# A change to a kernel

A Trainium2 kernel in Tile. Each change is traced through the code before it is run; then its result is given, and at the end why.

## The inputs

From the reference program:

~~~python
D_MODEL = 1024
BATCH = 1
SEQ = 256
DEPTH = 2
N_MIXERS = 2
N_POOL_GROUPS = 4
POOL_GROUP = D_MODEL // N_POOL_GROUPS
POOL_WINDOWS = (2, 4, 8, 16)
N_HEADS = 16
QK_NOPE = 64
QK_ROPE = 32
V_HEAD = 64
Q_LORA = D_MODEL // 4
KV_LORA = D_MODEL // 8
ROPE_THETA = 10000.0
D_FF = 11 * D_MODEL // 4
Q_BLOCK = 128
EPS = 1e-6
N_MOD = 9
N_POOL_LAYERS = (DEPTH + 1) // 2
N_MLA_LAYERS = DEPTH // 2
ATTN_SCALE = (QK_NOPE + QK_ROPE) ** -0.5
kernel_name = "hybrid_pool_mla_macaron_encoder"
_drawn_inputs = setup_inputs
def setup_inputs(seed: int = 0) -> dict:
    key = jax.random.key(seed)
    ks = jax.random.split(key, 20)
    n = jax.random.normal
    f32 = jnp.float32
    return {
        "x": n(ks[0], (BATCH, SEQ, D_MODEL), f32),
        "c": n(ks[1], (BATCH, D_MODEL), f32),
        "ada_w": n(ks[2], (DEPTH, D_MODEL, N_MOD * D_MODEL), f32) * (0.5 * D_MODEL ** -0.5),
        "ada_b": n(ks[3], (DEPTH, N_MOD * D_MODEL), f32) * 0.01,
        "norm_g": 1.0 + 0.05 * n(ks[4], (DEPTH, 6, D_MODEL), f32),
        "ffn_w_in": n(ks[5], (DEPTH, 2, D_MODEL, 2 * D_FF), f32) * D_MODEL ** -0.5,
        "ffn_w_out": n(ks[6], (DEPTH, 2, D_FF, D_MODEL), f32) * D_FF ** -0.5,
        "pool_w": n(ks[7], (N_POOL_LAYERS, N_POOL_GROUPS, POOL_GROUP, POOL_GROUP), f32) * POOL_GROUP ** -0.5,
        "pool_b": n(ks[8], (N_POOL_LAYERS, N_POOL_GROUPS, POOL_GROUP), f32) * 0.01,
        "pool_scale": 1.0 + 0.05 * n(ks[9], (N_POOL_LAYERS, D_MODEL), f32),
        "mla_w_in": n(ks[10], (N_MLA_LAYERS, D_MODEL, Q_LORA + KV_LORA + QK_ROPE), f32) * D_MODEL ** -0.5,
        "mla_q_norm": 1.0 + 0.05 * n(ks[11], (N_MLA_LAYERS, Q_LORA), f32),
        "mla_kv_norm": 1.0 + 0.05 * n(ks[12], (N_MLA_LAYERS, KV_LORA), f32),
        "mla_w_uq": n(ks[13], (N_MLA_LAYERS, Q_LORA, N_HEADS, QK_NOPE + QK_ROPE), f32) * Q_LORA ** -0.5,
        "mla_w_uk": n(ks[14], (N_MLA_LAYERS, KV_LORA, N_HEADS, QK_NOPE), f32) * KV_LORA ** -0.5,
        "mla_w_uv": n(ks[15], (N_MLA_LAYERS, KV_LORA, N_HEADS, V_HEAD), f32) * KV_LORA ** -0.5,
        "mla_w_o": n(ks[16], (N_MLA_LAYERS, N_HEADS * V_HEAD, D_MODEL), f32) * (N_HEADS * V_HEAD) ** -0.5,
    }
def setup_inputs(seed=0):
    import zlib
    import numpy as np
    out = dict(_drawn_inputs(seed))
    spreads = {}
    factors = {'pool_b': 4.215, 'mla_q_norm': 5.6}
    for name, (base, spread) in spreads.items():
        noise = np.random.default_rng([zlib.crc32(name.encode()), seed]).standard_normal(out[name].shape)
        drawn = base * np.exp(spread * noise) if base else spread * noise
        out[name] = __import__('jax').numpy.asarray(drawn.astype(out[name].dtype))
    for name, factor in factors.items():
        out[name] = (out[name] * factor).astype(out[name].dtype)
    return out
~~~

## The kernel

This version passes the check below. Parts that the changes do not touch are left out, as marked.

~~~python
import math
from contextlib import ExitStack
import numpy as np
import concourse.bass as bass
import concourse.tile as tile
from concourse import mybir
from concourse.masks import make_identity
from concourse._compat import with_exitstack
F32 = mybir.dt.float32
F32R = mybir.dt.float32r
AF = mybir.ActivationFunctionType
ALU = mybir.AluOpType
AX = mybir.AxisListType
P = 128
D = 1024
S = 256
NT = S // P
KD = D // P
# ... lines 19 to 25 left out
GW = D // NG
# ... lines 27 to 32 left out
def kernel_body(
# ... lines 34 to 36 left out
    c_in: bass.AP,
    ada_w: bass.AP,
    ada_b: bass.AP,
    norm_g: bass.AP,
# ... lines 41 to 56 left out
):
    nc = tc.nc
    PSUM = bass.MemoryType.PSUM
    cpool = ctx.enter_context(tc.tile_pool(name="const", bufs=1))
    hlp = ctx.enter_context(tc.tile_pool(name="hl", bufs=N_HL))
    rawp = ctx.enter_context(tc.tile_pool(name="raw", bufs=N_RAW))
    rowp = ctx.enter_context(tc.tile_pool(name="row", bufs=2))
    smallp = ctx.enter_context(tc.tile_pool(name="small", bufs=2))
    statp = ctx.enter_context(tc.tile_pool(name="stat", bufs=4))
    psum = ctx.enter_context(tc.tile_pool(name="psum", bufs=2, space=PSUM))
    def hl_tile(name, dt=F32R):
        return hlp.tile([P, 2048], dt, tag="hl", name=name)
    def raw_tile(name):
        return rawp.tile([P, 2048], F32, tag="raw", name=name)
    def tr_tile(name):
        return psum.tile([P, 512], F32, tag="tr", name=name)
    def acc_tile(t, name):
        return [psum.tile([P, 512], F32, tag=f"acc{t}{hf}", name=f"{name}_{hf}", bufs=1) for hf in range(2)]
    def hT_tile(t, part, name):
        return rowp.tile([P, KD, P], F32R, tag=f"hT{part}{t}", name=name, bufs=1)
    def split(h, lo, src):
        nc.scalar.copy(h, src)
        nc.vector.tensor_sub(lo, src, h.bitcast(F32))
    def mm3(ps, lh, ll, rh, rl, first, last):
        nc.tensor.matmul(ps, lhsT=lh, rhs=rh, start=first, stop=False)
        nc.tensor.matmul(ps, lhsT=lh, rhs=rl, start=False, stop=False)
        nc.tensor.matmul(ps, lhsT=ll, rhs=rh, start=False, stop=last)
    def warm(n, tag, bufs):
        scratch = psum.tile([P, 512], F32, tag=tag, name="warm", bufs=bufs)
        def more(n):
            for _ in range(n):
                nc.tensor.matmul(scratch[:, 0:P], lhsT=ident, rhs=ident, start=True, stop=True)
# ... lines 89 to 95 stand in the diff
    ident = cpool.tile([P, P], F32, name="ident")
    make_identity(nc, ident)
    ones_raw = rowp.tile([P, 512], F32, tag="hs", name="ones_raw", bufs=4)[:, 0:P]
    nc.vector.memset(ones_raw, 1.0)
    ones_r = cpool.tile([P, P], F32R, name="ones")
    nc.vector.tensor_copy(ones_r, ones_raw)
# ... lines 102 to 127 stand in the diff
                ada_b[1:2, :].rearrange("l (r p) -> (l r) p", p=P),
                mla_q_norm.rearrange("l (r p) -> (l r) p", p=P),
                mla_kv_norm.rearrange("l (r p) -> (l r) p", p=P),
            ],
            C_B + 72,
        )
    class Bulk:
        def __init__(self):
            self.tasks = []
            self.loaded = 0
            self.highs = 0
            self.done = 0
            self.fin = []
            self.after = []
        def add(self, key, load, high, low):
            self.tasks.append((key, load, high, low))
        def index(self, key):
            return next((i for i, t in enumerate(self.tasks) if t[0] == key), -1)
        def advance(self):
            while self.loaded < len(self.tasks):
                out = sum(t[3] is not None for t in self.tasks[self.done : self.loaded])
                if out >= N_RAW:
# ... lines 150 to 183 left out
        def until(self, key):
            i = self.index(key)
            while self.done <= i:
                self.step()
# ... lines 188 to 191 left out
        def finish_pe(self, n=99):
            self.after += [f() for f in self.fin[:n]]
            self.fin = self.fin[n:]
        def finish(self, n=99):
            self.finish_pe(n)
            for f in self.after:
                f()
            self.after = []
    bulk = Bulk()
    def split_work(name, st, put, width=2048):
        def high(lo_=0, hi_=width):
            if lo_ == 0:
                st.append(hl_tile(f"{name}H"))
            nc.scalar.copy(st[1][:, lo_:hi_], st[0][:, lo_:hi_])
        put_done = []
        def low(lo_=0, hi_=width, engine=nc.vector):
            if not put_done:
                st.append(hl_tile(f"{name}L"))
            raw, h, lo = st
            engine.tensor_sub(lo[:, lo_:hi_], raw[:, lo_:hi_], h[:, lo_:hi_].bitcast(F32))
            if not put_done:
                put_done.append(put(h, lo))
        return high, low
    mods = {}
    held = {}
    def ada_vector(layer, m, finish, hold=None, prefetch=None):
        st = {}
        wv = ada_w[layer].rearrange("(p k) n -> p k n", k=KD)
        def load(q):
            def go():
                if q == 1 and prefetch is not None:
                    prefetch()
                raw = raw_tile(f"ada{layer}{m}{q}")
                nc.sync.dma_start(
                    raw.rearrange("p (k n) -> p k n", k=2), wv[:, 2 * q : 2 * q + 2, m * D : (m + 1) * D]
                )
                st[q] = raw
            return go
        def compute(q):
            def go(j0=0, j1=2, n0=0, n1=D):
                rv = st[q].rearrange("p (k n) -> p k n", k=2)
                if q == 0 and j0 == 0:
                    st["acc"] = rowp.tile([P, D], F32, tag="acc", name=f"aacc{layer}{m}", bufs=3)
                acc = st["acc"]
                for j in range(j0, j1):
                    ada_step(acc[:, n0:n1], rv[:, j, n0:n1], 2 * q + j)
                if q == 3 and j1 == 2:
                    if hold is None:
                        bulk.fin += finish.parts(acc) if hasattr(finish, "parts") else [lambda: finish(acc)]
                    else:
                        held[hold] = lambda *args: finish(acc, *args)
            return go
        return [(("ada", layer, m, q), load(q), None, compute(q)) for q in range(4)]
    def ada_half(layer, m, hf, accs, pieces=(1, 1)):
        st = {}
        wv = ada_w[layer].rearrange("(p k) n -> p k n", k=KD)
        c0 = m * D + hf * 512
        def load(q):
            def go():
                raw = raw_tile(f"adah{m}{hf}{q}")
                rv = raw.rearrange("p (k n) -> p k n", k=4)
                for k in range(0, 4, 4 // pieces[q]):
                    ks = slice(k, k + 4 // pieces[q])
                    nc.sync.dma_start(rv[:, ks, :], wv[:, 4 * q + ks.start : 4 * q + ks.stop, c0 : c0 + 512])
                st[q] = raw
            return go
        def compute(q):
            def go():
                rv = st.pop(q).rearrange("p (k n) -> p k n", k=4)
                if m not in accs:
                    accs[m] = rowp.tile([P, D], F32, tag="acc", name=f"aacc{layer}{m}", bufs=3)
                acc = accs[m][:, hf * 512 : (hf + 1) * 512]
                for j in range(4):
                    ada_step(acc, rv[:, j, :], 4 * q + j)
                if q == 1:
# ... lines 267 to 272 stand in the diff
        else:
            nc.vector.scalar_tensor_tensor(acc, w, sc[:, k : k + 1], acc, op0=ALU.mult, op1=ALU.add)
    def finish_cols(layer, m, js=range(KD)):
        def go(acc, ps=None):
            ps = tr_tile(f"ps_mod{layer}{m}") if ps is None else ps
            j0, n = js[0], len(js)
            for j in js:
                nc.tensor.matmul(
                    ps[:, j : j + 1],
                    lhsT=acc[:, (j - j0) * P : (j - j0 + 1) * P],
                    rhs=ones[:, 0:1],
                    start=True,
                    stop=True,
                )
            if (layer, m) not in mods:
                mods[layer, m] = cpool.tile([P, KD], F32, name=f"mod{layer}{m}")
            col = mods[layer, m][:, j0 : j0 + n]
            b = C_B + layer * 72 + m * KD + j0
            def after():
                nc.vector.tensor_add(col, ps[:, j0 : j0 + n], cols[:, b : b + n])
                if m % 3 == 1:
                    g = (layer * 6 + 2 * (m // 3)) * KD + j0
                    nc.vector.scalar_tensor_tensor(col, col, 1.0, cols[:, g : g + n], op0=ALU.add, op1=ALU.mult)
            return after
        return go
    def finish_turned(layer, m):
        def parts(acc):
            def part(hf):
                ps = tr_tile(f"ps_turn{layer}{m}{hf}")
                for j in range(4):
                    c0 = (hf * 4 + j) * P
                    nc.tensor.transpose(ps[:, j * P : (j + 1) * P], acc[:, c0 : c0 + P], ident)
                if hf == 0:
                    mods[layer, m] = cpool.tile([P, KD], F32, name=f"mod{layer}{m}")
                col = mods[layer, m]
                def after():
                    nc.vector.reduce_sum(col[:, hf * 4 : hf * 4 + 4], ps.rearrange("p (j q) -> p j q", j=4), axis=AX.X)
                    if hf == 1:
                        b = C_B + layer * 72 + m * KD
                        nc.vector.tensor_add(col, col, cols[:, b : b + KD])
                        if m % 3 == 1:
                            g = (layer * 6 + 2 * (m // 3)) * KD
                            nc.vector.scalar_tensor_tensor(
                                col, col, 1.0, cols[:, g : g + KD], op0=ALU.add, op1=ALU.mult
                            )
                return after
# ... lines 319 to 321 left out
        finish.parts = parts
        return finish
    def shift_scale(layer, sub, held_ones=()):
        pieces = []
        for m in (3 * sub, 3 * sub + 1):
            hold = m in held_ones
            pieces += ada_vector(layer, m, (finish_cols if hold else finish_turned)(layer, m), (layer, m) if hold else None)
        return pieces
    def reduce_held(layer, m, *bank):
        return held.pop((layer, m))(*bank)
    def gate(layer, sub, hold=None, in_parts=True):
        m = 3 * sub + 2
        rows = []
        def prefetch():
            for hf in range(2):
                for ap in (
                    ada_b[layer : layer + 1, m * D + hf * 512 : m * D + (hf + 1) * 512],
                    norm_g[layer, 2 * sub + 1 : 2 * sub + 2, hf * 512 : (hf + 1) * 512],
                ):
                    r = rowp.tile([P, 512], F32, tag="bc", name="bc", bufs=4)
                    nc.sync.dma_start(r, ap.to_broadcast([P, 512]))
                    rows.append(r)
        def half(acc, dst, hf, ps, halves=None, staged=None):
            sl = slice(hf * 512, (hf + 1) * 512)
# ... lines 346 to 348 left out
            else:
                for i, part in enumerate(halves):
                    nc.tensor.matmul(ps, lhsT=ones_r, rhs=part, start=i == 0, stop=i == 1)
            if staged is not None:
                staged.append(lambda: nc.scalar.copy(dst[:, sl], ps))
            def after():
                nc.vector.tensor_add(dst[:, sl], ps if staged is None else dst[:, sl], rows[2 * hf])
                nc.vector.scalar_tensor_tensor(
                    dst[:, sl], dst[:, sl], 1.0, rows[2 * hf + 1], op0=ALU.add, op1=ALU.mult
                )
            return after
        def row_tile():
            mods[layer, m] = rowp.tile([P, D], F32, tag="G", name=f"G{layer}{sub}", bufs=1)
            return mods[layer, m]
        def finish(acc, banks, staged=None):
            dst = row_tile()
            afters = [half(acc, dst, hf, banks[hf], staged=staged) for hf in range(2)]
            def after(halves):
                for hf in halves:
                    afters[hf]()
            return after
        def parts(acc):
            st = []
            def part(hf):
                if hf == 0:
                    st.append(row_tile())
                return half(acc, st[0], hf, tr_tile(f"ps_row{layer}{m}{hf}"), splits[hf])
            splits = [None, None]
            for hf in range(2) if in_parts else ():
                pair = [rowp.tile([P, 512], F32R, tag="hs", name=f"row{x}", bufs=4) for x in "HL"]
# ... lines 379 to 381 left out
        finish.parts = parts
        return ada_vector(layer, m, finish, hold, prefetch)
    def rstd(ss, k):
        ms = statp.tile([P, 1], F32, tag="ms", name="ms")
        nc.vector.scalar_tensor_tensor(ms, ss[:, 0:1], float(k * EPS), ss[:, 1:2], op0=ALU.add, op1=ALU.add)
        r = statp.tile([P, 1], F32, tag="r", name="r")
        nc.gpsimd.tensor_tensor(r, ms, mhalf, op=ALU.pow)
        return r
    def sumsq_half(ss, src, hf, scale):
        junk = rowp.tile([P, 512], mybir.dt.bfloat16, tag="junk", name="junk", bufs=1)
        nc.scalar.activation(
            junk, src, AF.Square, scale=scale, accum_out=ss[:, hf : hf + 1]
# ... lines 394 to 396 left out
        for hf in range(2):
            sumsq_half(ss, y[hf], hf, (1.0 / 32.0) / weight)
        return ss
    def post_norm(t, y, weight, G, early=(0, 1), ss=None):
        tmp = rowp.tile([P, D], F32, tag="xr", name=f"tmp{t}")
# ... lines 402 to 404 left out
        r = rstd(ss, 1.0 / (weight * weight))
# ... lines 406 to 408 left out
    def post_add(t, y, norm, G, last=False):
        r, tmp, early = norm
        s2 = None if last else statp.tile([P, 2], F32, tag="ss", name="s2")
        for hf in range(2):
            sl = slice(hf * 512, (hf + 1) * 512)
            if hf in early:
                nc.vector.scalar_tensor_tensor(xt[t][:, sl], tmp[:, sl], r, xt[t][:, sl], op0=ALU.mult, op1=ALU.add)
            else:
                nc.vector.scalar_tensor_tensor(tmp[:, sl], y[hf], r, G[:, sl], op0=ALU.mult, op1=ALU.mult)
                nc.vector.tensor_add(xt[t][:, sl], xt[t][:, sl], tmp[:, sl])
            if last:
                nc.sync.dma_start(out[0, t * P : (t + 1) * P, sl], xt[t][:, sl])
            else:
                sumsq_half(s2, xt[t][:, sl], hf, 1.0 / 32.0)
# ... lines 423 to 425 left out
    def pre_xr(t, s2):
        return pre_scale(t, rstd(s2, 1.0))
    def pre_scale(t, r):
        xr = rowp.tile([P, D], F32, tag="xr", name=f"xr{t}")
        nc.scalar.activation(xr[:, 0:512], xt[t][:, 0:512], AF.Copy, scale=r)
        nc.vector.tensor_scalar(xr[:, 512:1024], xt[t][:, 512:1024], r, None, op0=ALU.mult)
        return xr
    def turn_half(t, hf, xr, ps=None):
        ps = tr_tile(f"ps_h{t}{hf}") if ps is None else ps
        for j in range(4):
            kk = hf * 4 + j
            nc.tensor.transpose(ps[:, j * P : (j + 1) * P], xr[:, kk * P : (kk + 1) * P], ident)
        return ps
    def mod_half(t, hf, ps, hT, layer, sub, on_act):
        A, B = mods[layer, 3 * sub + 1], mods[layer, 3 * sub]
        hh, hl = hT
        pv = ps.rearrange("p (j q) -> p j q", j=4)
        h = rowp.tile([P, 512], F32, tag="hs", name=f"hs{t}{hf}", bufs=4)
        hv = h.rearrange("p (j q) -> p j q", j=4)
        bsl = slice(hf * 4, hf * 4 + 4)
        if on_act:
            for j in range(4):
                kk = hf * 4 + j
                nc.scalar.activation(
                    hv[:, j, :], pv[:, j, :], AF.Identity, bias=B[:, kk : kk + 1], scale=A[:, kk : kk + 1]
                )
        else:
            for j in range(4):
                kk = hf * 4 + j
                nc.vector.tensor_scalar(
                    hv[:, j, :], pv[:, j, :], A[:, kk : kk + 1], B[:, kk : kk + 1], op0=ALU.mult, op1=ALU.add
                )
        def high():
            if on_act:
                nc.vector.tensor_copy(hh[:, bsl, :], hv)
            else:
                nc.scalar.copy(hh[:, bsl, :], hv)
        def low():
            nc.vector.tensor_sub(hl[:, bsl, :], hv, hh[:, bsl, :].bitcast(F32))
        return high, low, h
# ... lines 466 to 468 left out
    def pre(t, xr, layer, sub, mid=nop, banks=(None, None)):
        hT = new_hT(t)
        h0, l0, _ = mod_half(t, 0, turn_half(t, 0, xr, banks[0]), hT, layer, sub, True)
        h1, l1, _ = mod_half(t, 1, turn_half(t, 1, xr, banks[1]), hT, layer, sub, False)
# ... lines 473 to 477 left out
        return hT
    class FFN:
# ... lines 480 to 484 left out
        def load_in(self, raw, c, q):
            wi = ffn_w_in[self.layer, self.fi].rearrange("(k p) (u n) -> p k u n", p=P, u=2)
            rv = raw.rearrange("p (k u n) -> p k u n", k=4, u=2)
            for u in range(2):
                nc.sync.dma_start(rv[:, :, u, :], wi[:, 4 * q : 4 * q + 4, u, c * CW : (c + 1) * CW])
        def task_in(self, c, q):
            st = []
            def load():
                raw = raw_tile(f"wi{c}{q}")
                self.load_in(raw, c, q)
                st.append(raw)
            def put(h, lo):
                self.wi[c, q] = (h.rearrange("p (k n) -> p k n", k=4), lo.rearrange("p (k n) -> p k n", k=4))
            return (("wi", self.layer, self.fi, c, q), load, *split_work(f"wi{c}{q}", st, put))
        def task_in_whole(self, c, q):
            def load():
                raw = hl_tile(f"wi{c}{q}", F32)
                self.load_in(raw, c, q)
                self.wi[c, q] = raw.rearrange("p (k n) -> p k n", k=4)
            return (("wi", self.layer, self.fi, c, q), load, None, None)
        def task_out(self, c):
            wo = ffn_w_out[self.layer, self.fi].rearrange("(a p) d -> p a d", p=P)
            st = []
            def load():
                raw = raw_tile(f"wo{c}")
                nc.sync.dma_start(raw.rearrange("p (a d) -> p a d", a=2), wo[:, 2 * c : 2 * c + 2, :])
                st.append(raw)
            def put(h, lo):
                self.wo[c] = (h.rearrange("p (a d) -> p a d", a=2), lo.rearrange("p (a d) -> p a d", a=2))
            return (("wo", self.layer, self.fi, c), load, *split_work(f"wo{c}", st, put))
        def plan(self, ada, first_chunk=0, extra_out=None, last=NCH - 1):
            ada = list(ada)
            slots = list(range(max(2, first_chunk - 1), last))
            per = {c: len(ada) * (i + 1) // len(slots) - len(ada) * i // len(slots) for i, c in enumerate(slots)}
            seq = []
            take = lambda n: [ada.pop(0) for _ in range(min(n, len(ada)))]
            if extra_out is not None:
                seq += [self.task_out(extra_out)]
            for c in range(first_chunk, NCH):
                if c == 2:
                    seq += [self.task_out(1)]
                seq += [self.task_in(c, 0), self.task_in(c, 1)]
# ... lines 527 to 534 left out
        def need_in(self, c, q):
            bulk.until(("wi", self.layer, self.fi, c, q))
        def high_in(self, c, q):
            bulk.high(("wi", self.layer, self.fi, c, q))
        def high_out(self, c):
            bulk.high(("wo", self.layer, self.fi, c))
        def need_out(self, c):
            bulk.until(("wo", self.layer, self.fi, c))
        def mm_in(self, ps, c, t, hT, ks):
            hh, hl = hT
            for k in ks:
                wh, wl = self.wi[c, k // 4]
                mm3(ps, hh[:, k, :], hl[:, k, :], wh[:, k % 4, :], wl[:, k % 4, :], k == 0, k == KD - 1)
        def act(self, ps, c, t):
            sil = smallp.tile([P, CW], F32, tag="sil", name=f"sil{c}{t}")
            nc.scalar.activation(sil, ps[:, 0:CW], AF.Silu)
# ... lines 551 to 553 left out
        def inn(self, c, t, hT, mid=nop):
            ps = psum.tile([P, 512], F32, tag="in", name=f"in{c}{t}")
            self.mm_in(ps, c, t, hT, range(4))
            mid()
            self.mm_in(ps, c, t, hT, range(4, KD))
# ... lines 559 to 568 left out
        def outt(self, c, t, mid=nop):
# ... lines 570 to 574 left out
            parts = [
# ... lines 576 to 619 left out
        def head_first(self, hT, h0, halves):
# ... lines 621 to 691 left out
        def body(self, c0, hT, c1=NCH - 2):
# ... lines 693 to 695 left out
        def tail(self, hT, post0, pre0, after, next_weights, nxt=None, between=nop, between2=(nop, nop), silu_done=nop):
# ... lines 697 to 718 left out
            xr = after(s2)
# ... lines 720 to 730 left out
    def pool_task():
        st = []
        def load():
            raw = raw_tile("pw")
            nc.sync.dma_start(
                raw.rearrange("p (k n) -> p k n", n=GW), pool_w[0].rearrange("g (a p) n -> p (g a) n", p=P)
            )
            st.append(raw)
# ... lines 739 to 753 left out
        for hf in range(2):
# ... lines 755 to 767 left out
        for hf in range(2):
# ... lines 769 to 789 left out
        for hf in halves:
# ... lines 791 to 794 left out
    def mla_tasks():
        wv = mla_w_in.rearrange("(k p) n -> p k n", p=P)
        n_in = 4 * WIN_COLS
        def add(key, fill, width, put):
            st = []
            def load():
                raw = raw_tile(key)
                fill(raw)
                st.append(raw)
            bulk.add((key,), load, *split_work(key, st, put, width))
        for q in range(2):
            add(
                f"mwi{q}",
                lambda raw, q=q: nc.sync.dma_start(
                    raw[:, :n_in].rearrange("p (k n) -> p k n", k=4), wv[:, 4 * q : 4 * q + 4, :]
# ... lines 810 to 819 left out
        def fill_ukv(raw):
            nc.sync.dma_start(raw[:, 0:1024], mla_w_uk)
            nc.sync.dma_start(raw[:, 1024:2048], mla_w_uv)
        add("mukv", fill_ukv, 2048, lambda h, lo: mla.__setitem__("ukv", (h, lo)))
        for q in range(2):
            add(
                f"muq{q}",
                lambda raw, q=q: nc.sync.dma_start(raw, mla_w_uq[q * P : (q + 1) * P, :]),
# ... lines 828 to 831 left out
        for q in range(4):
            add(
                f"mwo{q}",
                lambda raw, q=q: nc.sync.dma_start(
                    raw.rearrange("p (j d) -> p j d", j=2), wov[:, 2 * q : 2 * q + 2, :]
# ... lines 837 to 842 left out
    def mla_consts():
        mla["ktab"] = cpool.tile([P, NT, 64], F32, name="ktabs")
# ... lines 845 to 849 left out
    def mla_latents(t, hT, mid=nop):
        hh, hl = hT
        ps = psum.tile([P, 512], F32, tag="in", name=f"lat{t}")
        for k in range(KD):
# ... lines 854 to 856 left out
            mm3(ps[:, :WIN_COLS], hh[:, k, :], hl[:, k, :], wh[:, k % 4, :], wl[:, k % 4, :], k == 0, k == KD - 1)
        return ps
    def mla_latents_sq(t, ps):
        junk = rowp.tile([P, 512], mybir.dt.bfloat16, tag="junk", name="junk", bufs=1)
        ss = statp.tile([P, 2], F32, tag="ss", name="ss")
        nc.scalar.activation(junk[:, :QL], ps[:, :QL], AF.Square, scale=QL**-0.5, accum_out=ss[:, 0:1])
        nc.scalar.activation(junk[:, :KVL], ps[:, QL : QL + KVL], AF.Square, scale=KVL**-0.5, accum_out=ss[:, 1:2])
        cn = rowp.tile([P, 512], F32, tag="hs", name=f"cn{t}", bufs=4)
        kr = statp.tile([P, 64], F32, tag="kr", name="kr", bufs=2)
# ... lines 866 to 872 left out
    def mla_latents_norm(t, ps, ss, cn):
# ... lines 874 to 877 left out
        def scale():
            nc.vector.tensor_scalar(cn[:, :QL], ps[:, :QL], r[:, 0:1], None, op0=ALU.mult)
            nc.scalar.activation(cn[:, QL : QL + KVL], ps[:, QL : QL + KVL], AF.Copy, scale=r[:, 1:2])
        return scale
    def mla_latT(t, cn):
        if t == 0:
            lats = [rowp.tile([P, D], F32R, tag="acc", name=f"latT{i}", bufs=3) for i in range(2)]
            mla["latT"] = lats
        lq, lk = mla["latT"]
        ts = slice(t * P, (t + 1) * P)
# ... lines 888 to 891 left out
        pt = tr_tile(f"ps_lat{t}")
        for j in (2, 3, 0, 1):
            nc.tensor.transpose(pt[:, j * P : (j + 1) * P], cn[:, j * P : (j + 1) * P], ident)
        cs = rowp.tile([P, 512], F32, tag="hs", name=f"cs{t}", bufs=4)
        nc.vector.tensor_mul(
            cs[:, : 3 * P].rearrange("p (j q) -> p j q", j=3),
            pt[:, : 3 * P].rearrange("p (j q) -> p j q", j=3),
            cols[:, C_Q : C_Q + 3].unsqueeze(2).to_broadcast([P, 3, P]),
# ... lines 900 to 904 left out
    def mla_values(t):
        ckh, ckl = mla["ck"]
        uh, ul = mla["ukv"]
        ts = slice(t * P, (t + 1) * P)
        v = rowp.tile([P, D], F32, tag=f"hTH{t}", name=f"v{t}", bufs=1)
# ... lines 910 to 912 left out
        for hf in range(2):
            sl = slice(hf * 512, (hf + 1) * 512)
            wsl = slice(1024 + hf * 512, 1024 + (hf + 1) * 512)
# ... lines 916 to 918 left out
            copies.append(lambda put=put, sl=sl, ps=ps: put(v[:, sl], ps))
# ... lines 920 to 923 left out
    def mla_heads(during_act, during):
# ... lines 925 to 927 left out
        kt = [
            rowp.tile([P, KD, P], F32R, tag=f"hTL{s}", name=f"kT{s}", bufs=1)
# ... lines 930 to 933 left out
        def rotary_keys(s):
            for x, kr_x in enumerate(mla["kr"]):
                nc.vector.tensor_copy(kt[s][64:128, 0, x, :], kr_x[64:128, :].bitcast(F32))
                nc.scalar.copy(kt[s][0:64, 1, x, :], kr_x[0:64, :].bitcast(F32))
        oTh = hl_tile("oTH").rearrange("p (j q) -> p j q", j=KD)
        oTl = hl_tile("oTL").rearrange("p (j q) -> p j q", j=KD)
        mla["o"] = (oTh, oTl)
        accs = {}
        st = {}
        LATE = HEADS - 3
        def att(i, h):
            if i not in accs:
                accs[i] = acc_tile(i, f"att{i}")
            return accs[i][h % 2]
        def pe_k(h):
            pr = h // 2
            ps = tr_tile(f"ps_k{pr}")
            wsl = slice(pr * P, (pr + 1) * P)
            mm3(ps[:, :S], uh[:, wsl], ul[:, wsl], ckh, ckl, True, True)
            st["k", pr] = ps
        def k_high(h):
            pr, s = h // 2, (h // 2) % 2
            for o in range(2):
                b = slice(o * 64, o * 64 + 64)
                nc.scalar.copy(kt[s][b, o, 0, :], st["k", pr][b, :S])
        def k_low(h):
            pr, s = h // 2, (h // 2) % 2
            ps = st.pop(("k", pr))
            for o in range(2):
                b = slice(o * 64, o * 64 + 64)
                nc.vector.tensor_sub(kt[s][b, o, 1, :], ps[b, :S], kt[s][b, o, 0, :].bitcast(F32))
        def pe_q(h):
            ps = tr_tile(f"ps_q{h}")
            wsl = slice(h * P, (h + 1) * P)
# ... lines 968 to 975 left out
        def q_high(h):
            qh = smallp.tile([P, S], F32R, tag="gH", name=f"qh{h}", bufs=3)
            nc.scalar.copy(qh, st["q", h])
            st["qh", h] = qh
        def q_low(h):
            ql = smallp.tile([P, S], F32R, tag="gL", name=f"ql{h}", bufs=3)
            nc.vector.tensor_sub(ql, st["q", h], st["qh", h].bitcast(F32))
            st["q", h] = (st.pop(("qh", h)), ql)
        def pe_s(h):
            s = (h // 2) % 2
            qh, ql = st.pop(("q", h))
            ps = psum.tile([P, 512], F32, tag="in", name=f"s{h}")
            for t in range(NT):
                ts = slice(t * P, (t + 1) * P)
# ... lines 990 to 998 left out
        def s_exp(h):
            ps, nm = st.pop(("s", h)), st.pop(("nm", h))
            p = rowp.tile([P, 512], F32, tag="hs", name=f"p{h}", bufs=4)
# ... lines 1002 to 1015 left out
        def pe_pt(h):
            p = st.pop(("p", h))
            ps = att(0, h) if h < LATE else tr_tile(f"pt{h}")
            pv = ps.rearrange("p (k q) -> p k q", k=2)
            for kk in range(2):
                for t in range(NT):
                    nc.tensor.transpose(
                        pv[:, kk, t * P : (t + 1) * P], p[:, t * S + kk * P : t * S + (kk + 1) * P], ident
                    )
            st["pt", h] = ps
        def pt_copy(h):
            if h % 2 == 0:
                st["pT", h // 2] = rowp.tile([P, 2, 2, S], F32, tag="xr", name=f"pT{h // 2}")
            nc.scalar.copy(st["pT", h // 2][:, h % 2], st.pop(("pt", h)).rearrange("p (k q) -> p k q", k=2))
        def pe_pv(h):
            pr = h // 2
            pT = st.pop(("pT", pr))
            ps = (att(1, pr) if h < LATE + 1 else psum.tile([P, 512], F32, tag="in", name=f"pv{h}"))[:, 0:S]
# ... lines 1034 to 1045 left out
        def o_low(h):
            nc.vector.tensor_sub(oTl[:, h // 2, :], st.pop(("o", h // 2)), oTh[:, h // 2, :].bitcast(F32))
# ... lines 1048 to 1067 left out
            on(i, 5, odd(pe_pv))
            on(i, 2, s_exp)
            on(i, 6, odd(o_low))
            during(i)
            on(i, 0, q_high)
            on(i, 0, even(k_low))
    def mla_out(t, acc, js):
        oTh, oTl = mla["o"]
        ts = slice(t * P, (t + 1) * P)
        for j in js:
            wh, wl = mla["wo", j // 2]
            for lhs, rhs, f, l in (
                (oTh, wh, j == 0, False),
                (oTh, wl, False, False),
                (oTl, wh, False, j == KD - 1),
            ):
                for hf in range(2):
                    nc.tensor.matmul(
                        acc[hf],
                        lhsT=lhs[:, j, ts],
                        rhs=rhs[:, j % 2, hf * 512 : (hf + 1) * 512],
                        start=f,
                        stop=l,
# ... lines 1091 to 1102 stand in the diff
    for t_ in first:
        bulk.add(*t_)
    ss2 = shift_scale(0, 2, (6, 7))
    f0.plan(ss1[4:] + gate(0, 0, in_parts=False) + ss2[:4] + gate(0, 1, hold="pool") + ss2[4:6], first_chunk=4, extra_out=2)
    pool_task()
    for t_ in ss2[6:]:
        bulk.add(*t_)
    f2.plan(gate(0, 2) + shift_scale(1, 0) + shift_scale(1, 1))
    f3.plan(gate(1, 0) + shift_scale(1, 2, (6, 7)) + gate(1, 1, hold="mla"))
    mla_tasks()
    f5.plan(gate(1, 2), last=NCH - 3)
    def first_rstd(t):
        s2 = statp.tile([P, 2], F32, tag="ss", name="s2")
        for hf in range(2):
            sumsq_half(s2, xt[t][:, hf * 512 : (hf + 1) * 512], hf, 1.0 / 32.0)
        return s2
    def chain1_of(y, weight, G, layer, sub, ss=None):
        def gen():
            r = post_norm(1, y, weight, G, ss=ss)
            yield
            s2 = post_add(1, y, r, G)
            yield
            xr = pre_xr(1, s2)
            yield
            yield pre(1, xr, layer, sub, banks=acc_tile(1, "ps_h1"))
        return gen
    def ffn(f, hT0, chain1, layer, sub, nlayer, nsub, next_weights, nxt=None, silu_done=nop):
        hT1 = f.head(hT0, chain1)
        f.body(2, [hT0, hT1])
        return ffn_tail(f, [hT0, hT1], layer, sub, nlayer, nsub, next_weights, nxt, silu_done=silu_done)
    def ffn_tail(f, hT, layer, sub, nlayer, nsub, next_weights, nxt=None, between=nop, between2=(nop, nop), silu_done=nop):
        G = lambda: mods[layer, 3 * sub + 2]
        return f.tail(
            hT,
            lambda acc: post(0, acc, 0.5, G()),
            lambda xr: pre(0, xr, nlayer, nsub),
            lambda s2: pre_xr(0, s2),
            next_weights,
            nxt,
            between,
# ... lines 1143 to 1181 stand in the diff
        for high, _, _ in late:
            high()
# ... lines 1184 to 1191 stand in the diff
    f0.body(4, hT, 5)
    turn_late()
    f0.body(5, hT)
    def to_pool():
        bulk.until(("pw",))
    ada2, ada3 = ("ada", 0, 7, 2), ("ada", 0, 7, 3)
    def last_ada2():
        pool_consts()
        bulk.low_part(ada2, 1, 2, True, 512, D)
    hT0 = ffn_tail(
        f0, hT, 0, 0, 0, 1, to_pool,
        between=lambda: bulk.low_part(ada2, 0, 1, False),
        between2=(lambda: bulk.low_part(ada2, 1, 2, False, 0, 512), last_ada2),
    )
    acc1 = f0.acc[1]
    z0 = pool_map(0, hT0)
    r = post_norm(1, acc1, 0.5, mods[0, 2])
    for dst, src in z0:
        nc.scalar.copy(dst, src)
    s2 = post_add(1, acc1, r, mods[0, 2])
    rows_of_gate = held["pool"]([psum.tile([P, 512], F32, tag="in", name=f"ps_row{hf}") for hf in range(2)])
    rows_of_gate([0])
    accp0 = pool_bias(0)
    pool_mix(accp0, 0, 0)
    xr = pre_xr(1, s2)
    rows_of_gate([1])
    bulk.low_part(ada3, 0, 1, False)
    f2.high_in(0, 0)
    hT1 = pre(1, xr, 0, 1)
# ... lines 1221 to 1223 left out
    f2.high_in(0, 1)
# ... lines 1225 to 1227 left out
    f2.high_in(1, 0)
# ... lines 1229 to 1232 left out
    more = warm(0, "in", 2)
    after = [reduce_held(0, 6)]
    more(2)
    after += [reduce_held(0, 7)]
    more(6)
    y0 = pool_scale_rows(0, accp0)
    r = post_norm(0, y0, 1.0, mods[0, 5], (0,))
    s2 = post_add(0, y0, r, mods[0, 5])
    y1 = pool_scale_rows(1, accp1, (0,))
    xr = pre_xr(0, s2)
    pool_scale_rows(1, accp1, (1,))
    ss = post_sq(y1, 1.0)
    for f in after:
        f()
    hT0 = pre(0, xr, 0, 2)
# ... lines 1248 to 1250 left out
    hT0 = ffn(f2, hT0, chain1_of(y1, 1.0, mods[0, 5], 0, 2, ss), 0, 2, 1, 0, next_f3, ("wi", 1, 0, 1, 0))
    def next_mla():
        bulk.until(("mwi1",))
        mla_consts()
    hT0 = ffn(f3, hT0, chain1_of(f2.acc[1], 0.5, mods[0, 8], 1, 0), 1, 0, 1, 1, next_mla, silu_done=lambda: preload(AF.Exp))
    acc1 = f3.acc[1]
    lat0 = mla_latents(0, hT0)
    after = [reduce_held(1, 7, psum.tile([P, 512], F32, tag="acc00", name="ps_mod17", bufs=1))]
    mla_query_consts()
    r = post_norm(1, acc1, 0.5, mods[1, 2])
    bulk.high(("mukv",))
    s2 = post_add(1, acc1, r, mods[1, 2])
    bulk.low_part(("mukv",), 1024, 2048, False)
    xr = pre_xr(1, s2)
    ss0, cn0 = mla_latents_sq(0, lat0)
    scale0 = mla_latents_norm(0, lat0, ss0, cn0)
    hT1 = pre(1, xr, 1, 1)
# ... lines 1268 to 1276 left out
    after += [reduce_held(1, 6, psum.tile([P, 512], F32, tag="acc01", name="ps_mod16", bufs=1))]
    for f in after:
        f()
    warm(2, "acc10", 1)
# ... lines 1281 to 1284 left out
    more = warm(0, "in", 2)
# ... lines 1286 to 1300 left out
    def during(i):
        if i == 1:
            out_acc["v"] = mla_values(1)
        elif i == 2:
            for f in out_acc.pop("v"):
# ... lines 1306 to 1311 left out
        elif i == HEADS + 2:
            out_acc[0] = acc_tile(0, "accm0")
            mla_out(0, out_acc[0], range(0, 4))
            bulk.until(("mwo2",))
            rows_of_gate([0])
        elif i == HEADS + 3:
            bulk.until(("mwo3",))
            rows_of_gate([1])
            f5.high_in(0, 0)
        elif i == HEADS + 5:
            mla_out(0, out_acc[0], range(4, 7))
            preload(AF.Silu)
# ... lines 1324 to 1327 left out
    r = post_norm(0, acc0, 1.0, mods[1, 5])
    s2 = post_add(0, acc0, r, mods[1, 5])
    acc1 = acc_tile(1, "accm1")
    mla_out(1, acc1, range(0, 6))
    f5.high_in(0, 1)
    xr = pre_xr(0, s2)
    f5.need_in(0, 1)
    f5.high_in(1, 0)
    hT0 = pre(0, xr, 1, 2)
    mla_out(1, acc1, range(6, 8))
    hT1 = f5.head(hT0, chain1_of(acc1, 1.0, mods[1, 5], 1, 2))
    f5.body(2, [hT0, hT1])
    f5.tail([hT0, hT1], lambda acc: post(0, acc, 0.5, mods[1, 8], True), nop, nop, nop)
    post(1, f5.acc[1], 0.5, mods[1, 8], True)
def _shape_constants():
    f = np.float32
    t = np.arange(S)
    mix = np.zeros((S, NG, S), f)
    for g, w in enumerate((2, 4, 8, 16)):
# ... lines 1347 to 1356 left out
    scale = f(96.0**-0.5)
    qtab = np.stack([np.concatenate([one, rope]), np.concatenate([rope, one])], axis=1) * scale
# ... lines 1359 to 1363 left out
_INS = [
    "x", "c", "ada_w", "ada_b", "norm_g", "ffn_w_in", "ffn_w_out", "pool_w", "pool_b", "pool_scale",
# ... lines 1366 to 1368 left out
def kernel(**inputs):
# ... lines 1370 to 1382 left out
    host["mla_w_uk"] = host["mla_w_uk"][0].reshape(KVL, D)
    host["mla_w_uv"] = host["mla_w_uv"][0].reshape(KVL, D)
# ... lines 1385 to 1387 left out
    for name in _INS:
        a = np.ascontiguousarray(host[name])
        arrays[f"in_{name}_dram"] = a
        args.append(
            nc.dram_tensor(f"in_{name}_dram", a.shape, mybir.dt.from_np(a.dtype), kind="ExternalInput").ap()
        )
    args.append(nc.dram_tensor("out_0_dram", (1, S, D), F32, kind="ExternalOutput").ap())
# ... lines 1395 to 1398 left out
~~~

## The check

Each version is built for the chip and then run in the instruction-level simulator with its race detector on. The run must end, and the outputs must be finite and agree with the reference within bounds. A version can fail by a data race, a semaphore race, a deadlock, NaN or inf, wrong values, a read of memory that it has not written, or a refusal by the build. The simulator fills memory that was never written with NaN and refuses most reads of bytes that still belong to an earlier tile. Tile gives a tile its slot at its first write; tiles of one tag take their slots in the order in which the code first writes them, while other ready work may be reordered; a deadlock over slots is found when the kernel is built.

## Change 1, to the kernel above

~~~diff
--- before.py
+++ after.py
@@ -89,7 +89,7 @@
         more(n)
         return more
     c_col = cpool.tile([P, KD], F32, name="c_col")
-    nc.sync.dma_start(c_col, c_in.rearrange("o (p k) -> p (o k)", k=KD))
+    nc.scalar.dma_start(c_col, c_in.rearrange("o (p k) -> p (o k)", k=KD))
     xt = [rowp.tile([P, D], F32, tag=f"x{t}", name=f"x{t}", bufs=1) for t in range(NT)]
     def load_x(t):
         nc.sync.dma_start(xt[t], x_in[0, t * P : (t + 1) * P, :])
@@ -102,26 +102,28 @@
     ones = ones_r.bitcast(F32)
     mhalf = cpool.tile([P, 1], F32, name="mhalf")
     nc.vector.memset(mhalf, -0.5)
+    zeros = cpool.tile([P, 4], F32, name="zeros")
+    nc.vector.memset(zeros, 0.0)
     sc = cpool.tile([P, KD], F32, name="sc")
-    nc.scalar.activation(sc, c_col, AF.Silu)
     cols = cpool.tile([P, 96 + 144 + 3], F32, name="cols")
     C_B = 96
     C_Q = 96 + 144
     C_KV = C_Q + 2
-    def load_columns(parts, base):
+    def load_columns(parts, base, queue=nc.sync):
         rows = rowp.tile([P, 512], F32, tag="bc", name="rows", bufs=4)[:, :P]
         n = 0
         for ap in parts:
             r = ap.shape[0]
-            nc.sync.dma_start(rows[n : n + r, :], ap)
+            queue.dma_start(rows[n : n + r, :], ap)
             n += r
         def turn():
             ps = tr_tile("ps_cols")
             nc.tensor.transpose(ps[:, :n], rows[:n, :], ident[:n, :n])
             nc.vector.tensor_copy(cols[:, base : base + n], ps[:, :n])
         return turn
-    turn_g = load_columns([norm_g.rearrange("l m (j p) -> (l m j) p", p=P)], 0)
-    turn_b = load_columns([ada_b[0:1, :].rearrange("l (r p) -> (l r) p", p=P)], C_B)
+    turn_g = load_columns([norm_g.rearrange("l m (j p) -> (l m j) p", p=P)], 0, nc.scalar)
+    turn_b = load_columns([ada_b[0:1, :].rearrange("l (r p) -> (l r) p", p=P)], C_B, nc.scalar)
+    nc.scalar.activation(sc, c_col, AF.Silu)
     def load_columns_late():
         return load_columns(
             [
@@ -267,6 +269,44 @@
                     bulk.fin.append(lambda: finish_cols(layer, m, range(hf * 4, hf * 4 + 4))(acc))
             return go
         return [(("adah", m, hf, q), load(q), None, compute(q)) for q in range(2)]
+    def ada_half_pe(layer, m, pieces):
+        wv = ada_w[layer].rearrange("(p k) n -> p k n", k=KD)
+        c0 = m * D
+        st = {}
+        def load(q):
+            def go():
+                raw = raw_tile(f"adah{m}0{q}")
+                rv = raw.rearrange("p (k n) -> p k n", k=4)
+                for k in range(0, 4, 4 // pieces):
+                    ks = slice(k, k + 4 // pieces)
+                    nc.sync.dma_start(rv[:, ks, :], wv[:, 4 * q + ks.start : 4 * q + ks.stop, c0 : c0 + 512])
+                st[q] = rv
+            return go
+        def compute(q):
+            def go():
+                if q == 0:
+                    st["ps"] = tr_tile(f"ps_sum{m}")
+                    nc.tensor.matmul(st["ps"][:, 0:4], lhsT=ident, rhs=zeros, start=True, stop=False, skip_group_check=True)
+                ps, rv = st["ps"], st.pop(q)
+                for k in range(4):
+                    for j in range(4):
+                        nc.tensor.matmul(
+                            ps[:, j : j + 1],
+                            lhsT=rv[:, k, j * P : (j + 1) * P],
+                            rhs=sc[:, 4 * q + k : 4 * q + k + 1],
+                            start=False,
+                            stop=False,
+                            skip_group_check=True,
+                        )
+                if q == 1:
+                    nc.tensor.matmul(ps[:, 0:4], lhsT=ident, rhs=zeros, start=False, stop=True, skip_group_check=True)
+                    mods[layer, m] = cpool.tile([P, KD], F32, name=f"mod{layer}{m}")
+                    b = C_B + layer * 72 + m * KD
+                    bulk.after.append(
+                        lambda: nc.vector.tensor_add(mods[layer, m][:, 0:4], ps[:, 0:4], cols[:, b : b + 4])
+                    )
+            return go
+        return [(("adah", m, 0, q), load(q), None, compute(q)) for q in range(2)]
     def ada_step(acc, w, k):
         if k == 0:
             nc.vector.tensor_scalar(acc, w, sc[:, 0:1], None, op0=ALU.mult)
@@ -1091,12 +1131,12 @@
                     )
     f0, f2, f3, f5 = FFN(0, 0), FFN(0, 1), FFN(1, 0), FFN(1, 1)
     accs = {}
-    first = ada_half(0, 0, 0, accs) + ada_half(0, 1, 0, accs, (1, 2))
+    first = ada_half_pe(0, 0, 2) + ada_half(0, 1, 0, accs, (2, 2))
     with_load = lambda t, f: (t[0], lambda: (t[1](), f()), *t[2:])
     first[1] = with_load(first[1], lambda: load_x(0))
-    first[2] = with_load(first[2], lambda: load_x(1))
+    first[3] = with_load(first[3], lambda: load_x(1))
     h01, h11 = ada_half(0, 0, 1, accs), ada_half(0, 1, 1, accs, (1, 2))
-    first += [f0.task_in_whole(0, 0), h01[0], f0.task_in(1, 0), h01[1], *h11, f0.task_in_whole(2, 0)]
+    first += [f0.task_in_whole(0, 0), f0.task_in(1, 0), *h01, h11[0], f0.task_in_whole(2, 0), h11[1]]
     ss1 = shift_scale(0, 1)
     first += [f0.task_in(0, 1), ss1[0], f0.task_in(1, 1), ss1[1], f0.task_in(2, 1), f0.task_out(0)]
     first += [ss1[2], f0.task_out(1), ss1[3], f0.task_in(3, 0), f0.task_in(3, 1)]
@@ -1143,39 +1183,48 @@
             between2,
             silu_done,
         )
-    bulk.until(("adah", 0, 0, 1))
     turn_g()
     turn_b()
-    bulk.finish_pe()
+    bulk.until(("adah", 0, 0, 1))
     s20 = first_rstd(0)
-    xr0 = pre_xr(0, s20)
     bulk.until(("adah", 1, 0, 0))
+    r0 = rstd(s20, 1.0)
     bulk.finish()
-    s21 = first_rstd(1)
-    xr1 = pre_xr(1, s21)
+    xr0 = rowp.tile([P, D], F32, tag="xr", name="xr0")
+    for hf in range(2):
+        nc.scalar.activation(xr0[:, hf * 512 : (hf + 1) * 512], xt[0][:, hf * 512 : (hf + 1) * 512], AF.Copy, scale=r0)
     hT = [new_hT(0), new_hT(1)]
     turned = [turn_half(0, 0, xr0)]
-    warm(6, "acc11", 1)
-    turned += [turn_half(1, 0, xr1, psum.tile([P, 512], F32, tag="acc10", name="ps_h10", bufs=1))]
-    warm(4, "acc11", 1)
+    scratch = psum.tile([P, 512], F32, tag="acc11", name="warm", bufs=1)
+    for _ in range(4):
+        nc.tensor.matmul(scratch, lhsT=ident, rhs=xt[0][:, 0:512], start=True, stop=True)
     bulk.until(("adah", 1, 0, 1))
+    s21 = first_rstd(1)
     bulk.finish()
-    parts = [mod_half(t, 0, ps, hT[t], 0, 0, t == 1) for t, ps in enumerate(turned)]
+    parts = [mod_half(0, 0, turned[0], hT[0], 0, 0, False)]
+    h_first = [parts[0][2]]
+    xr1 = pre_xr(1, s21)
     def first_halves():
-        bulk.until(("adah", 0, 1, 0))
+        ps = turn_half(1, 0, xr1, psum.tile([P, 512], F32, tag="acc10", name="ps_h10", bufs=1))
+        parts.append(mod_half(1, 0, ps, hT[1], 0, 0, True))
+        h_first.append(parts[1][2])
         yield
         for high, low, _ in parts:
             high()
             low()
+        f0.high_in(1, 0)
         bulk.until(("wi", 0, 0, 1, 0))
+        bulk.until(("adah", 0, 1, 0))
         yield
         bulk.until(("adah", 0, 1, 1))
         bulk.finish()
         late = [turn_half(0, 1, xr0)]
         yield
+        bulk.until(("adah", 1, 1, 0))
         yield
         bulk.until(("adah", 1, 1, 1))
         f0.high_in(0, 1)
+        yield
         bulk.finish()
         late += [turn_half(1, 1, xr1)]
         late = [mod_half(t, 1, ps, hT[t], 0, 0, t == 0) for t, ps in enumerate(late)]
@@ -1184,8 +1233,7 @@
         for _, low, _ in late:
             low()
         yield
-        yield
-    f0.head_first(hT, [p[2] for p in parts], first_halves())
+    f0.head_first(hT, h_first, first_halves())
     turn_late = load_columns_late()
     f0.unit(3, 0, hT[0])
     f0.unit(3, 1, hT[1])
~~~

### Trace

1. The hunks in order.
 - The `c_col` load moves from `nc.sync` to `nc.scalar`.
 - `zeros` [P,4] F32 is added in `cpool`. `load_columns` gets a `queue` argument, and the Silu that writes `sc` moves below the two column loads.
 - `ada_half_pe` is added. It uses raw tiles, one "tr" PSUM tile, `mods[0,0]` and `bulk.after`.
 - The `first` list is changed: m=0 half 0 uses the PE form, `load_x(1)` rides on task 3, and `h01`, `h11`, `wi10` and `wi20` are reordered.
 - The opening is reordered: the turns come first, then rstd, xr0, a scratch in "acc11", and only t=0's half is prepared.
 - The generator now makes t=1's half, its waits move, and the trailing yield goes. `head_first` receives `h_first`.

2. Scalar-queue loads. The Trainium skill's DMA page says DMAs issued from ACT are HWDGE, and these are plain fp32 copies, so the engine is legal. `nc.scalar.activation(sc, c_col, AF.Silu)` reads `c_col` after its DMA in trace order, and Tile makes the semaphore wait. `load_columns_late` passes no queue and keeps `nc.sync`. Each `rows[n:n+r]` is still written before its `turn()` transposes it: 96 rows for norm_g and 72 for ada_b.

3. Does `zeros` reach the matmul with the right shape? `lhsT=ident` is [128,128] F32 and `rhs=zeros` is [128,4] F32, giving [128,4] in `ps[:, 0:4]`. The memset of `zeros` is emitted before any task's compute. The growth is 32 bytes per partition (16 of data, padded to 32).

4. Arithmetic of `ada_half_pe`. `wv` has row index p*8+k, and `c_col` is laid out the same way by `(p k)`. Task q=0 loads k=0..3 in two DMAs of two k each (pieces=2), and q=1 loads k=4..7. At q=0, k=0, j=0 the matmul takes `rv[:, 0, 0:128]` against `sc[:, 0:1]` and adds to column 0. A middle trip, k=2, j=3, takes columns 384..511 and `sc[:, 2:3]`. The last trip, q=1, k=3, j=3, uses `sc[:, 7:8]`. Output partition n of column j is therefore the sum over p and k of w[p*8+k, j*128+n]·silu(c). That is the same column layout `finish_cols` gives with its ones column.

5. Do the accumulate bits hold? The PSUM page of the Trainium skill says `first_mm` clears the written-bits over the bank, and any matmul write sets them for its columns. The opening matmul with `start=True` writes zeros to columns 0..3 and sets their bits. All 32 single-column matmuls have `start=False`, so they add. The closing one adds zero with `stop=True`. No second `start=True` enters this bank while it is live, because a live "tr" tile owns its bank. The interleaved columns form one group opened over all four, and the five calls' `skip_group_check` flag lifts the group check on them. Whether the builder accepts the flag is not settled by a printed call elsewhere.

6. Is `ps` read once finished, and from the right place? `bulk.after.append(...)` is added during q=1's compute. The first `bulk.finish()` comes after `until(("adah", 1, 0, 0))` and runs the add with `cols[:, 96:100]`. `turn_b()` is now called before every `until`, so those columns are written. `fin` holds nothing yet, since m=1's finish is appended only at its q=1. `mods[0,0]` is created here. `h01`'s `finish_cols(0, 0, range(4, 8))` finds the key and writes columns 4..7. m=0 has m%3==0, so no gain multiply was lost.

7. What of `accs[0]`, whose first half nobody computes now? `ada_half(0,0,1)` makes the tile when `m not in accs` and writes `[:, 512:1024]` beginning with `k == 0`, an overwriting `tensor_scalar`. `finish_cols` receives that slice only, indexed by `(j - j0) * P`, so the unwritten half is never read.

8. "tr" slots (two). The two turns use and release them. ps_sum0 takes one and is released by the first finish's add. ps_h00 takes one and stays until `mod_half(0, 0, ...)`. ps_mod01 takes the other in the second finish and is released by `after`. No third tile is needed at once. Later, late0 and ps_mod00 coexist. In the last segment ps_mod01 releases within `bulk.finish()` before late1 is written. No cycle arises in the printed lines.

9. Is x loaded before use? `first[1]` carries `load_x(0)`, and `first_rstd(0)` follows `until(("adah", 0, 0, 1))`, which is task 1. `first[3]` carries `load_x(1)`, and `first_rstd(1)` follows `until(("adah", 1, 0, 1))`, task 3. Both DMAs are emitted before their readers.

10. xr0 and the scratch. Two ACT copies with `scale=r0` fill columns 0..511 and 512..1023 before `turn_half(0, 0, xr0)`. xr0 and xr1 take the two "xr" slots. The scratch matmul writes 512 fp32 columns, exactly one bank, from `xt[0][:, 0:512]`. Nothing reads it, so "acc11" is free once the four matmuls finish. `xt[0]` is updated only by later instructions, which Tile orders after these reads.

11. `mod_half(0, 0, ...)` on VectorE reads `mods[0,1]` and `mods[0,0]` columns 0..3. The first finish wrote `mods[0,0]`'s, and the second finish, just above, wrote `mods[0,1]`'s including the gain from `turn_g`. The scalars are [P,1] F32 columns and the PSUM input is the only tensor input.

12. Reordered tasks. After the four adah tasks come wi00 whole, wi10, h01 (two tasks), h11[0], wi20 whole, h11[1]. Segment 2 raises wi10's high, waits for it, then waits for h01[0]. Segment 3 waits for h01[1], segment 4 for h11[0], segment 5 for h11[1]. Each `until` is monotone along that list. wi20 is loaded by the time h11[1] is done, earlier than before. wi00 sits at index 4 as before and uses no raw slot, because its low is None.

13. Generator counts. The old yields are: after adah 010, after wi10, after late0, an empty one, and two at the end, six in all. The new ones are: after t=1's half, after adah 010, after late0, after adah 110, after `high_in(0, 1)`, and at the end, again six. The sixth `next` now performs the late modulation, which formerly came with the fifth. Would second-half reads fall between the fifth and sixth? That is decided inside `head_first`, whose lines are left out. The removal of one closing yield balances the one added, and the sixth segment was previously empty.

14. Does `head_first` read `h0[1]` before segment 1 appends it, or hold "acc10" before `ps_h10` wants it? `h_first` is passed as the same list that segment 1 extends, so a read after the first `next` finds it. The consumer's lines are left out, and no printed line contradicts that order.

15. Nothing printed fails. The riskiest new access is the PSUM read `ps[:, 0:4]` of the open-column sum. The sum is begun by the opening `rhs=zeros, start=True` matmul and ended by the closing one with `stop=True`, and the add that reads it is deferred to `bulk.after`. The remaining exposure is the unseen pacing of `head_first`, which could give an unwritten read or a slot cycle. The forecast is a pass.

Verdict before the run: it passes the check (chance of passing: 77 in 100).

### Result

The version passed the check.

## Why change 1 passed

A near version deadlocked:

~~~text
DeadlockException: Deadlock detected!
Tile ps_mod01_346 (needed by I-347, InstMatmult from kernel.py::320) is waiting for a slot of tag 'tr' of pool 'psum' (bufs=2); all of that tag's slots are held by ps_h01_299, ps_h11_323.
Tile wi21_369 (needed by I-370, InstDMACopy from kernel.py::529) is waiting for a slot of tag 'raw' of pool 'raw' (bufs=4); all of that tag's slots are held by ada030_291, ada031_338, wi01_270, wi11_320.
If the tiles on a line above must be live at the same time, raise bufs= for their tag or give some of them another tag.
  line 1443, in kernel: with _tile.TileContext(nc) as tc, tc.manual_schedule():
~~~

From that version to this one:

~~~diff
--- before.py
+++ after.py
@@ -1222,5 +1222,4 @@
         yield
         bulk.until(("adah", 1, 1, 0))
-        late += [turn_half(1, 1, xr1)]
         yield
         bulk.until(("adah", 1, 1, 1))
@@ -1228,4 +1227,5 @@
         yield
         bulk.finish()
+        late += [turn_half(1, 1, xr1)]
         late = [mod_half(t, 1, ps, hT[t], 0, 0, t == 0) for t, ps in enumerate(late)]
         for high, _, _ in late:
~~~

The place most easily broken is the two-slot "tr" tag at the end of `first_halves`. In the passing version `late = [turn_half(0, 1, xr0)]` takes one slot; then `bulk.finish()` takes the other for the tile named `ps_mod01` and its `after` releases it by reading it into `mods`; only then does `late += [turn_half(1, 1, xr1)]` take that slot. At most two "tr" tiles are live.

The near version had the second `turn_half` before the `until` for `("adah", 1, 1, 1)`, hence before `bulk.finish()`. Its message says so: `ps_mod01_346` waits for tag 'tr', held by `ps_h01_299` and `ps_h11_323`. Those two are read only by the `mod_half` calls after `bulk.finish()`, and these need the modulation columns which that finish writes; so neither slot could be freed. The message's second line, `wi21_369` waiting on the four raw slots, names `ada030_291` and `ada031_338` among the holders; it is likely a consequence of the same stall.

The rule comes from the code (bufs=2, the order of first writes) and the message.

On a chip. No chip run of this version is shown, and a pass in the simulator leaves that open.

The trace in hindsight. The forecast was right. Step 8 decided it: it put the release of `ps_mod01` in `bulk.finish()` before the second late tile, the ordering that the near version lacked.

Step 5 is false in "the five calls' `skip_group_check` flag": the added code has three such calls, the opening, the inner and the closing matmul, issuing 1 + 32 + 1 = 34 instructions.

Step 8's statement that ps_mod01 "is released by `after`" holds for m=1 in both halves. Its "late0 and ps_mod00 coexist" is not what the code requires: the `bulk.finish()` in that segment reads `ps_mod00` before `late = [turn_half(0, 1, xr0)]` is written, and the tile that must share the tag with late0 is `ps_mod01`.

Step 12 gives the wrong reason in "uses no raw slot, because its low is None": `task_in_whole` loads into an `hl_tile`, and the None leaves the task out of the count in `advance`.

The pass settles the doubt in step 5 about the builder accepting the flag, and the doubts in steps 13 to 15 about the pacing of `head_first`, as far as the simulator goes. Steps 13 and 14 rested on its left-out lines.

To carry over. When tasks that take a PSUM tile in a two-slot tag are moved, list the live tiles of that tag in order of first write, and check that each finish that needs a slot still finds one free, so that tiles whose readers depend on that finish never hold all the slots before it.
